# A change to a kernel

A Trainium2 kernel in raw Bass. Each change is traced through the code before it is run; then its result is given, and at the end why.

## The inputs

From the reference program:

~~~python
D_MODEL = 1024
BATCH = 1
SEQ = 512
DEPTH = 2
CTX_LEN = 256
GRID_W = 64
D_MIX = D_MODEL
ML_HEADS = 4
ML_DV = D_MIX // (2 * ML_HEADS)
ML_DK = ML_DV // 2
ML_CHUNK = 64
CONV_W = 5
NA_HEADS = 8
NA_DH = (D_MIX - ML_HEADS * ML_DV) // NA_HEADS
NA_WIN_H = 8
NA_WIN_W = 16
NA_QB = 16
NA_BAND_W = 2 * NA_WIN_W
ROPE_BASE = 10000.0
PEER_HEADS = 8
PEER_NKEYS = 128
PEER_EXPERTS = PEER_NKEYS * PEER_NKEYS
PEER_TOPK = 16
PEER_DKEY = 256
PEER_TB = 128
N_MOD = 6
ML_QK_W = 2 * ML_HEADS * ML_DK
ML_V_W = ML_HEADS * ML_DV
ML_G_W = 4 * ML_HEADS
NA_W = NA_HEADS * NA_DH
D_IN = ML_QK_W + 2 * ML_V_W + ML_G_W + 3 * NA_W
DEEPNORM_ALPHA = (2.0 * DEPTH) ** 0.25
DEEPNORM_BETA = (8.0 * DEPTH) ** -0.25
LN_EPS = 1e-5
kernel_name = 'hybrid_mlstm_natten_peer_dit'
_drawn_inputs = setup_inputs
def setup_inputs(seed: int = 0) -> dict:
    key = jax.random.key(seed)
    ks = jax.random.split(key, 20)
    f32 = jnp.float32
    def nrm(k, shape, scale):
        return scale * jax.random.normal(k, shape, f32)
    L = DEPTH
    gate_base = jnp.repeat(jnp.array([0.0, 3.0, 0.0, 3.0], f32), ML_HEADS)
    return {
        'x': nrm(ks[0], (BATCH, SEQ, D_MODEL), 1.0),
        'c': nrm(ks[1], (BATCH, D_MODEL), 1.0),
        'ctx': nrm(ks[2], (BATCH, CTX_LEN, D_MODEL), 1.0),
        'c_ctx': nrm(ks[3], (D_MODEL,), 1.0),
        'ada_w': nrm(ks[4], (L, D_MODEL, N_MOD * D_MODEL), D_MODEL ** -0.5),
        'ada_b': nrm(ks[5], (L, N_MOD * D_MODEL), 0.02),
        'w_in': nrm(ks[6], (L, D_MODEL, D_IN), D_MODEL ** -0.5),
        'b_gate': gate_base + nrm(ks[7], (L, ML_G_W), 0.1),
        'conv_w': nrm(ks[8], (L, CONV_W, ML_QK_W), CONV_W ** -0.5),
        'ml_norm_w': 1.0 + nrm(ks[9], (L, ML_V_W), 0.1),
        'na_rpb': nrm(ks[10], (L, NA_HEADS, 2 * NA_WIN_H - 1, 2 * NA_WIN_W - 1), 0.1),
        'w_out': nrm(ks[11], (L, D_MIX, D_MODEL), DEEPNORM_BETA * D_MIX ** -0.5),
        'ln1_w': 1.0 + nrm(ks[12], (L, D_MODEL), 0.1),
        'ln1_b': nrm(ks[13], (L, D_MODEL), 0.02),
        'peer_wq': nrm(ks[14], (L, D_MODEL, PEER_HEADS * PEER_DKEY), D_MODEL ** -0.5),
        'peer_keys': nrm(ks[15], (L, PEER_HEADS, 2, PEER_NKEYS, PEER_DKEY // 2), (PEER_DKEY // 2) ** -0.5),
        'peer_up': nrm(ks[16], (L, PEER_EXPERTS, D_MODEL), D_MODEL ** -0.5),
        'peer_down': nrm(ks[17], (L, PEER_EXPERTS, D_MODEL), DEEPNORM_BETA),
        'ln2_w': 1.0 + nrm(ks[18], (L, D_MODEL), 0.1),
        'ln2_b': nrm(ks[19], (L, D_MODEL), 0.02),
    }
def setup_inputs(seed=0):
    import zlib
    import numpy as np
    out = dict(_drawn_inputs(seed))
    spreads = {}
    factors = {'na_rpb': 4.967}
    for name, (base, spread) in spreads.items():
        noise = np.random.default_rng([zlib.crc32(name.encode()), seed]).standard_normal(out[name].shape)
        drawn = base * np.exp(spread * noise) if base else spread * noise
        out[name] = jnp.asarray(drawn.astype(out[name].dtype))
    for name, factor in factors.items():
        out[name] = (out[name] * factor).astype(out[name].dtype)
    return out
~~~

## The kernel

This version passes the check below. Parts that the changes do not touch are left out, as marked.

~~~python
from contextlib import ExitStack
import numpy as np
import concourse.bass as bass
from concourse import mybir
F32 = mybir.dt.float32
U32 = mybir.dt.uint32
BF16 = mybir.dt.bfloat16
ALU = mybir.AluOpType
ACT = mybir.ActivationFunctionType
AX = mybir.AxisListType
P = 128
D = 1024
KD = D // P
L = 2
CTX, SEQ = 256, 512
NT, NCT = (CTX + SEQ) // P, CTX // P
T = CTX + SEQ
GRID_W = 64
ROWS = SEQ // GRID_W
MLH, DV, DK = 4, 128, 64
NAH, DH = 8, 64
QB, BAND, WIN = 16, 32, 16
NBAND = GRID_W // QB
BAND_LO = [min(max(b * QB - WIN // 2, 0), GRID_W - BAND) for b in range(NBAND)]
LOC = ROWS * BAND
N_MOD = 6
SH1, SC1, G1, SH2, SC2, G2 = range(N_MOD)
D_IN = 3088
COL_ML, COL_V, COL_O, COL_G, COL_NQ, COL_NK, COL_NV = 0, 512, 1024, 1536, 1552, 2064, 2576
PH, NKEY, TOPK = 8, 128, 16
NEXP = NKEY * NKEY
ALPHA = (2.0 * L) ** 0.25
EPS = 1e-5
LOWEST = -3.0e38
MASKED = -1.0e30
RING = 8
EXP_AT, NORM_AT = 11, 14
LEAD = 2
C_ID, C_ROT, C_TRI, C_IOTA, C_KEEP, C_MASK, C_COS, C_SIN, C_END = 0, 128, 256, 512, 528, 528, 1552, 2064, 2576
def shape_constants():
# ... lines 41 to 51 left out
    for b in range(NBAND):
# ... lines 53 to 56 left out
        c[:, C_MASK + b * LOC:C_MASK + (b + 1) * LOC] = np.tile(np.where(ok, 0.0, MASKED), (1, ROWS))
# ... lines 58 to 63 left out
class Chain:
    def __init__(self, eng, sem, token=None):
        self.eng, self.sem, self.token, self.n = eng, sem, token, 0
    def link(self, ins):
        self.n += 1
        ins.then_inc(self.sem, 1)
        self.eng.wait_ge(self.sem, self.n)
        return ins
    def restart(self):
        self.eng.sem_inc(self.token, 1)
        self.eng.sem_clear(self.sem)
        self.n = 0
def proj_jobs(l):
# ... lines 77 to 82 left out
    def ml(c):
        out = [("M", c, "x", "a")]
        if q_ctx or c >= 2:
            out.append(("M", c, "c", "a"))
        return out
    jobs += ml(0) + ml(1) + [("X", 0, "x", "v")] + ml(2) + [("R", 0, "x", "v")] + ml(3) + [("R", 1, "x", "v")]
    for kind in "QK":
        for c in range(4):
            jobs.append((kind, c, "x", "va"[c % 2]))
            if q_ctx or kind == "K":
                jobs.append((kind, c, "c", "av"[c % 2]))
            if kind == "Q" and c < 2:
                jobs.append(("R", 2 + c, "x", "v"))
    for t in range(NT):
# ... lines 97 to 99 left out
    for n in range(2 * NBAND + NCT):
        jobs.append(("B", n, "x", "v"))
    return jobs
def f_start(i, t0):
    return max(i, t0)
OFF_F = [sum(6 - m for m in range(i)) * P for i in range(6)]
OFF_B = [0, 5 * P, 11 * P, 12 * P, 14 * P, 17 * P]
N_BLK = 21 * P
def at_f(i, j):
    return OFF_F[i] + (j - i) * P
def at_b(i, j):
    if i < NCT:
        return OFF_B[i] + ((j - NCT) * P if j >= NCT else 4 * P + j * P)
    return OFF_B[i] + (j - NCT) * P
def b_sources(j):
    return list(range(j, NCT)) if j < NCT else [0, 1] + list(range(j, NT))
def b_len(i, t0):
    if i < NCT:
        return SEQ + ((i + 1) * P if t0 == 0 else 0)
    return (i - 1) * P
def tile_spans(l):
    return [(0, 1), (1, 2), (2, NT - 1), (NT - 1, NT)] if l < L - 1 else [(0, NT - NCT - 1), (NT - NCT - 1, NT - NCT)]
def attention_jobs(l):
    return [(b, h) for b in range(NBAND + (NCT if l < L - 1 else 0)) for h in range(NAH)]
def last_job(jobs, kind):
    return max(n for n, j in enumerate(jobs) if j[0] == kind) + 1
def chunk_end(jobs, c):
    kind, i = "MQK"[c // 4], c % 4
    return max(n for n, j in enumerate(jobs) if j[:2] == (kind, i)) + 1
def ordinals(jobs):
    count, out = {"v": 0, "a": 0}, []
    for j in jobs:
        count[j[3]] += 1
        out.append(count[j[3]])
    return out
def build(nc, xin, cT, consts, ada_w, ada_b, w_in, wg, bg, convw, ml_norm_w, bias, w_out, ln1, wqT, keysT,
          updown, ln2, mod_d, negm_d, out):
    with ExitStack() as ctx:
        def sb(name, shape, dt=F32):
            return ctx.enter_context(nc.sbuf_tensor(name, shape, dt))
        X = sb("X", [P, NT, D])
        CN = sb("CN", [P, C_KEEP])
# ... lines 142 to 144 left out
        ARENA_W = 45900
        arena = sb("arena", [P, ARENA_W])
        ident = CN[:, C_ID:C_ID + P]
        rot = CN[:, C_ROT:C_ROT + P]
        iota = CN[:, C_IOTA:C_IOTA + TOPK]
        class Region:
            def __init__(self, at=0):
                self.at = at
            def __call__(self, *shape):
                n = int(np.prod(shape))
                v = arena[:, self.at:self.at + n]
                self.at += n
                assert self.at <= ARENA_W, self.at
                if len(shape) == 2:
                    return v.rearrange("p (a b) -> p a b", a=shape[0])
                if len(shape) == 3:
                    return v.rearrange("p (a b c) -> p a b c", a=shape[0], b=shape[1])
                return v
# ... lines 163 to 169 left out
        nk = r(4, T)
        vband_at = r.at
        vband = r(2 * NBAND + NCT, 512)
# ... lines 173 to 195 left out
        rt = r(2, 512)
        assert r.at <= vml_at + NT * MLH * (DV + 1)
        r = Region(wtok_at + KD * 512)
        li, lf, lnl, cum = [r(T)[0:8, :] for _ in range(4)]
        r = Region(vband_at)
        gF, gB, eF, eB, nMf, nMb = [r(T)[0:8, :] for _ in range(6)]
        r = Region(mixer_top)
        mixT = r(KD, T)
        H = r(NT, 512)
        stat = r(NT * MLH, 2)
        rstd = r(NT * MLH)
        bns = r(4, 6)
        den = r(2, 2)
        rden = r(2, 2)
        nwrow = r(512)
        heads_top = r.at
        negm = r(2, 2, T)
        WD = r(2, N_BLK)
        biasb = r(2, 4, LOC)
        prob = r(2, 512)
        probT = r(2, 512)
        nmax = r(2)
        rsum = r(2)
        rinv = r(2)
        masks = r(NBAND, LOC)
        r = Region()
        wo = r(KD, D)
        g1r = r(2, D)
        ln1r = r(2, D)
        tmp = r(2, D)
        lns = r(2, 2, 6)
        mv = r(2)
        sd = r(2)
        r = Region()
        wk = r(KD, 2 * PH * NKEY)
        wk_flat = wk.rearrange("p k n -> p (k n)")
# ... lines 232 to 264 left out
        ps = [ctx.enter_context(nc.psum_tensor(f"ps{i}", [P, 512], F32)) for i in range(8)]
        sems = {}
        def sem(name):
            if name not in sems:
                sems[name] = ctx.enter_context(nc.semaphore(name))
            return sems[name]
        barrier = sem("stage_barrier")
        bar_n = {}
        def meet(e, who):
            bar_n[who] = bar_n.get(who, 0) + 1
            e.drain()
            e.sem_inc(barrier, 1)
            e.wait_ge(barrier, 5 * bar_n[who])
            e.sem_inc(sem("stage_passed"), 1)
        def reset(e, who, scope, ch=None):
            if who == "dve":
                for name, x in sems.items():
                    if name.startswith(scope):
                        ins = e.sem_clear(x)
                ch.link(ins)
            meet(e, who)
# ... lines 286 to 289 left out
        def _(e):
# ... lines 291 to 306 left out
            for l in range(L):
# ... lines 308 to 315 left out
                def load_tok(n):
                    col = (COL_V, COL_O, COL_NV)[n]
                    e.dma_start(wtok[:, n % 2], wv[:, :, col:col + 512]).then_inc(sem(f"L.wtok_loaded{n % 2}"), 16)
# ... lines 319 to 328 left out
                e.wait_ge(sem("L.proj_mm"), last_job(jobs, "X"))
# ... lines 330 to 332 left out
                meet(e, "sp")
                e.dma_start(nwrow, ml_norm_w[l:l + 1, :].to_broadcast([P, 512])).then_inc(sem("L.nw_loaded"), 16)
                for h in range(MLH):
                    if h >= 2:
                        e.wait_ge(sem("L.arg_ready"), (h - 1) * NT)
                    for d in range(2):
                        e.dma_start(negm[:, h % 2, d, :], negm_d[l, d, h:h + 1, :].to_broadcast([P, T])).then_inc(sem(f"L.negm_loaded{h % 2}"), 16)
                e.dma_start(masks.rearrange("p a b -> p (a b)"), consts[:, C_MASK:C_MASK + NBAND * LOC]).then_inc(sem("L.masks_loaded"), 16)
                for n in range(2 * NBAND):
                    if n >= 2:
                        e.wait_ge(sem("L.bias_used"), 4 * (n - 1))
                    e.dma_start(biasb[:, n % 2], bias[l, n // 2][:, 4 * (n % 2):4 * (n % 2) + 4, :]).then_inc(sem(f"L.bias_loaded{n % 2}"), 16)
                meet(e, "sp")
                e.dma_start(wo[:], w_out[l].rearrange("(k p) n -> p k n", p=P)).then_inc(sem("L.wo_loaded"), 16)
# ... lines 347 to 354 left out
                def mod_row(dst, cnd, v, name):
                    e.dma_start(dst, mod_d[l, cnd:cnd + 1, v * D:(v + 1) * D].to_broadcast([P, D])).then_inc(sem(name), 16)
# ... lines 357 to 372 left out
        def _(e):
# ... lines 374 to 389 left out
            for l in range(L):
# ... lines 391 to 446 left out
                meet(e, "pe")
                for h in range(MLH):
                    o = (h % 2) * DK
                    for i in range(NT):
                        m = h * NT + i
                        if m >= 2:
                            e.wait_ge(sem("L.w_ready"), m - 1)
                        kk = mlqk[o:o + DK, 2 + h // 2, i * P:(i + 1) * P]
                        mm = e.matmul(ps[m % 2][:], kk, mlqk[o:o + DK, h // 2, CTX:T], start=True, stop=True)
                        if i < NCT and q_ctx:
                            mm = e.matmul(ps[2 + m % 2][:, 0:CTX], kk, mlqk[o:o + DK, h // 2, 0:CTX], start=True, stop=True)
                        mm.then_inc(sem("L.s_ready"), 1)
                    e.wait_ge(sem("L.w_ready"), (h + 1) * NT)
                    for j in range(t0, NT):
                        m = h * (NT - t0) + j - t0
                        if m >= 2:
                            e.wait_ge(sem("L.h_done"), m - 1)
                        bank = ps[4 + m % 2]
                        for d, src, at in ((0, list(range(j + 1)), at_f), (1, b_sources(j), at_b)):
                            for i in src:
                                mm = e.matmul(bank[:, d * (DV + 1):(d + 1) * (DV + 1)], WD[:, d, at(i, j):at(i, j) + P],
                                              vml[:, i, h, :], start=(i == src[0]), stop=(i == src[-1]))
                        mm.then_inc(sem("L.num_ready"), 1)
                for t in range(t0, NT):
                    e.wait_ge(sem("L.mlout"), t - t0 + 1)
                    if t >= t0 + 2:
                        e.wait_ge(sem("L.mlT_evac"), t - t0 - 1)
                    for h in range(MLH):
                        mm = e.transpose(ps[6 + t % 2][:, h * P:(h + 1) * P], H[:, t, h * P:(h + 1) * P], ident)
                    mm.then_inc(sem("L.mlT"), 1)
                att = attention_jobs(l)
                def scores(n):
                    b, h = att[n]
                    if n == 0:
                        e.wait_ge(sem("L.w_ready"), MLH * NT)
                    if n >= 2:
                        e.wait_ge(sem("L.p_exp"), n - 1)
                    o, c = (h % 2) * DH, h // 2
                    q = nq[o:o + DH, c, CTX + b * P:CTX + (b + 1) * P] if b < NBAND else nq[o:o + DH, c, (b - NBAND) * P:(b - NBAND + 1) * P]
                    if b < NBAND:
                        kb = nk[o:o + DH, c, CTX:T].rearrange("p (r w) -> p r w", w=GRID_W)[:, :, BAND_LO[b]:BAND_LO[b] + BAND]
                        e.matmul(ps[n % 2][:, 0:LOC], q, kb, start=True, stop=True)
                    e.matmul(ps[n % 2][:, LOC:512], q, nk[o:o + DH, c, 0:CTX], start=True, stop=True).then_inc(sem("L.s_att"), 1)
                def turn(n):
                    e.wait_ge(sem("L.p_ready"), n + 1)
                    if n >= 2:
                        e.wait_ge(sem("L.pT_ready"), n - 1)
                    for a in range(0 if att[n][0] < NBAND else 2, 4):
                        mm = e.transpose(ps[2 + n % 2][:, a * P:(a + 1) * P], prob[:, n % 2, a * P:(a + 1) * P], ident)
                    mm.then_inc(sem("L.pT_mm"), 1)
                def values(n):
                    b, h = att[n]
                    e.wait_ge(sem("L.pT_ready"), n + 1)
                    if n == 0:
                        e.wait_ge(sem("L.h_done"), MLH * (NT - t0))
                    if n >= 2:
                        e.wait_ge(sem("L.o_att"), n - 1)
                    first = 0 if b < NBAND else 2
                    for a in range(first, 4):
                        vt = 2 * b + a if a < 2 else 2 * NBAND + a - 2
                        mm = e.matmul(ps[4 + n % 2][:, 0:P], vband[:, vt, (h // 2) * P:(h // 2 + 1) * P],
                                      probT[:, n % 2, a * P:(a + 1) * P], start=(a == first), stop=(a == 3))
                    mm.then_inc(sem("L.o_mm"), 1)
                for n in range(len(att) + 2):
                    if n < len(att):
                        scores(n)
                    if 1 <= n <= len(att):
                        turn(n - 1)
                    if n >= 2:
                        values(n - 2)
                meet(e, "pe")
                e.wait_ge(sem("L.wo_loaded"), 16)
                for t in range(t0, NT):
                    m = t - t0
                    if m >= 4:
                        e.wait_ge(sem("L.y_read"), m - 3)
                    for hf in range(2):
                        for k in range(KD):
                            mm = e.matmul(ps[2 * (m % 4) + hf][:], mixT[:, k, t * P:(t + 1) * P], wo[:, k, hf * 512:(hf + 1) * 512],
                                          start=(k == 0), stop=(k == KD - 1))
                    mm.then_inc(sem("L.y_ready"), 1)
                meet(e, "pe")
                e.wait_ge(sem("L.keys_loaded"), 16)
                for n in range(4 * PH):
# ... lines 531 to 535 left out
                    for k in range(4):
                        mm = e.matmul(ps[n % 8][:, k * P:(k + 1) * P], wqs[:, c, (4 * j + k) * P:(4 * j + k + 1) * P], keys[:, c, :], start=True, stop=True)
                    mm.then_inc(sem("L.wk_mm"), 1)
                meet(e, "pe")
                nt = NT - t0
                def turn_u(t):
                    e.wait_ge(sem("L.u_ready"), t + 1)
                    for k in range(KD):
                        mm = e.transpose(ps[4 + k // 4][:, (k % 4) * P:(k % 4 + 1) * P], u_next[:, k * P:(k + 1) * P], ident)
                    mm.then_inc(sem("L.uT_mm"), 1)
                def key_scores(unit, h, lead):
                    if lead < 2 or unit >= 1:
                        e.wait_ge(sem("L.route_read"), unit + 2 - lead)
                    bank = ps[2 + (unit % 2 if lead == 2 else 0)]
                    for k in range(KD):
                        mm = e.matmul(bank[:, 0:2 * NKEY], uTs[:, k, :], wk_flat[:, bass.ds(h * (2 * NKEY) + k * (2 * PH * NKEY), 2 * NKEY)],
                                      start=(k == 0), stop=(k == KD - 1))
                    mm.then_inc(sem("L.key_mm"), 1)
                def weigh(n, k):
                    e.wait_ge(sem("L.diag_ready"), n + (k + 1))
                    for hf in range(2):
                        mm = e.matmul(ps[hf][:], diag[:, k % 2, :], ring[:, k % RING, D + hf * 512:D + (hf + 1) * 512],
                                      start=False, stop=False, skip_group_check=True)
                    mm.then_inc(sem("L.slot_done"), 1)
# ... lines 560 to 595 left out
        def _(e):
# ... lines 597 to 600 left out
            for l in range(L):
# ... lines 602 to 605 left out
                def silu(c):
                    e.wait_ge(sem("L.conv_done"), c + 1)
                    if c >= 2:
                        e.wait_ge(sem("L.rope_done"), c - 1)
                    if q_ctx or c >= 2:
                        e.activation(mlqk[:, c, 0:CTX], cvs[:, c % 2, 0:CTX], ACT.Silu).then_inc(sem("L.silu_ctx"), 1)
                    e.activation(ysil[:, c % 2, :], cvs[:, c % 2, 260:772], ACT.Silu).then_inc(sem("L.silu_done"), 1)
                done = 0
                for n, (kind, i, part, ev) in enumerate(jobs):
# ... lines 615 to 635 left out
                    elif kind == "Q":
# ... lines 637 to 639 left out
                        else:
                            ins = e.activation(nq[:, i, 0:CTX], bank[:, 0:CTX], ACT.Copy, scale=DH ** -0.5)
                    elif kind == "K":
                        ins = e.activation(nk[:, i, tc], bank[:, 0:width], ACT.Copy)
                    elif kind == "V":
                        ins = e.activation(vml[:, i, :, 0:DV], bank[:, :].rearrange("p (h d) -> p h d", h=MLH), ACT.Copy)
                    elif kind == "O":
                        ins = e.activation(sigo[:, i, :], bank[:], ACT.Sigmoid)
                    ins.then_inc(sem("L.proj_evac_a"), 1)
                    done += 1
                    if kind == "G" and i == 1 and part == "c":
                        e.wait_ge(sem("L.proj_evac_a"), done)
                        ch.link(e.activation(lnl, lf, ACT.Abs))
                        ch.link(e.activation(lnl, lnl, ACT.Exp, scale=-1.0))
                        e.activation(lnl, lnl, ACT.Ln, bias=1.0).then_inc(sem("L.ln_done"), 1)
                        e.wait_ge(sem("L.negm_ready"), 2)
                        ch.link(e.activation(eF, eF, ACT.Exp, scale=-1.0))
                        e.activation(eB, eB, ACT.Exp, scale=-1.0).then_inc(sem("L.gates_done"), 1)
                    if kind == "M" and i >= 1 and (part == "c" or (not q_ctx and i < 2)):
                        silu(i - 1)
                        if i == 3:
                            silu(3)
                meet(e, "act")
                for h in range(MLH):
                    for i in range(NT):
                        m = h * NT + i
                        e.wait_ge(sem("L.arg_ready"), m + 1)
                        fa, fn = at_f(i, f_start(i, t0)), (NT - f_start(i, t0)) * P
                        ch.link(e.activation(WD[:, 0, fa:fa + fn], WD[:, 0, fa:fa + fn], ACT.Exp))
                        ba, bn = OFF_B[i], b_len(i, t0)
                        e.activation(WD[:, 1, ba:ba + bn], WD[:, 1, ba:ba + bn], ACT.Exp).then_inc(sem("L.decay_ready"), 1)
                e.wait_ge(sem("L.h_done"), MLH * (NT - t0))
                e.wait_ge(sem("eps_set"), 1)
                e.activation(rstd[:, t0 * MLH:], stat[:, t0 * MLH:, 1], ACT.Sqrt, bias=epsc[:, 0:1]).then_inc(sem("L.hsd"), 1)
                for t in range(t0, NT):
                    e.wait_ge(sem("L.mlT"), t - t0 + 1)
                    e.activation(mixT[:, 0:MLH, t * P:(t + 1) * P], ps[6 + t % 2][:, :].rearrange("p (h t) -> p h t", h=MLH), ACT.Copy).then_inc(sem("L.mlT_evac"), 1)
                att = attention_jobs(l)
                for n in range(len(att) + 1):
                    if n < len(att):
                        b, h = att[n]
                        a0 = 0 if b < NBAND else LOC
                        e.wait_ge(sem("L.nmax_ready"), n + 1)
                        if n >= 2:
                            e.wait_ge(sem("L.pT_mm"), n - 1)
                        e.activation(prob[:, n % 2, a0:512], ps[n % 2][:, a0:512], ACT.Exp, bias=nmax[:, n % 2:n % 2 + 1],
                                     accum_out=rsum[:, n % 2:n % 2 + 1]).then_inc(sem("L.p_exp"), 1)
                    if n >= 1:
                        m = n - 1
                        a0 = 0 if att[m][0] < NBAND else LOC
                        e.wait_ge(sem("L.pT_mm"), m + 1)
                        if m >= 2:
                            e.wait_ge(sem("L.o_mm"), m - 1)
                        e.activation(probT[:, m % 2, a0:512], ps[2 + m % 2][:, a0:512], ACT.Copy).then_inc(sem("L.pT_ready"), 1)
                meet(e, "act")
                for t in range(t0, NT):
                    e.wait_ge(sem("L.var1"), t - t0 + 1)
                    e.activation(sd[:, 0:1], mv[:, 1:2], ACT.Sqrt, bias=epsc[:, 0:1]).then_inc(sem("L.sd1"), 1)
                meet(e, "act")
                for n in range(0, 4 * PH, 2):
                    c = n // 2
                    e.wait_ge(sem("L.wk_mm"), n + 1)
                    e.activation(wk[:, 0:4, c * NKEY:(c + 1) * NKEY], ps[n % 8][:, :].rearrange("p (k n) -> p k n", k=4), ACT.Copy).then_inc(sem("L.wk_evac_a"), 1)
                meet(e, "act")
                nt = NT - t0
                def keep_uT(t):
                    e.wait_ge(sem("L.uT_mm"), t + 1)
                    e.sem_inc(sem("act_token"), 1)
                    e.wait_ge(sem("L.key_mm"), t * PH)
                    e.sem_inc(sem("act_token"), 1)
                    for j in range(2):
                        ins = e.activation(uTs[:, 4 * j:4 * j + 4, :], ps[4 + j][:, :].rearrange("p (k n) -> p k n", k=4), ACT.Copy)
                    ins.then_inc(sem("L.uT_ready"), 1)
                def gate_exp(un):
                    e.wait_ge(sem("L.route_done"), un + 1)
                    e.sem_inc(sem("act_token"), 1)
                    e.activation(gate_all[:, bass.ds(un * TOPK, TOPK)], gate_all[:, bass.ds(un * TOPK, TOPK)], ACT.Exp).then_inc(sem("L.gexp"), 1)
                def unit(un, route):
                    for k in range(TOPK):
                        e.wait_ge(sem("L.dot_done"), un * TOPK + (k + 1))
                        e.activation(acts[:, k:k + 1], dots[:, k:k + 1], ACT.Gelu_apprx_tanh).then_inc(sem("L.act_done"), 1)
                        if k == EXP_AT and route:
                            gate_exp(un + LEAD)
                def tile(t, more):
                    with e.Fori(0, PH - LEAD) as h:
                        unit(t * PH + h, True)
                    if more:
                        keep_uT(t + 1)
                    with e.Fori(0, LEAD) as h:
                        unit(t * PH + h + (PH - LEAD), more)
                    e.wait_ge(sem("L.var2"), t + 1)
                    e.activation(sd2[:, 0:1], mv2[:, 1:2], ACT.Sqrt, bias=epsc[:, 0:1]).then_inc(sem("L.sd2"), 1)
                e.wait_ge(sem("L.uT_mm"), 1)
                for j in range(2):
# ... lines 734 to 787 left out
        def _(e):
# ... lines 789 to 791 left out
            for n in range(24):
                e.wait_ge(sem("mod_mm"), n + 1)
                one = 1.0 if (n % 12) // 2 in (SC1, SC2) else 0.0
                e.scalar_tensor_tensor(out=modrow[0:2, n * 512:(n + 1) * 512], in0=ps[n % 4][0:2, :], scalar=one,
                                       in1=adab[0:2, n * 512:(n + 1) * 512], op0=ALU.add, op1=ALU.add).then_inc(sem("mod_row"), 1)
            e.wait_ge(sem("modcol_t"), L)
            for l in range(L):
                e.tensor_copy(modcol[:, l].rearrange("p a b -> p (a b)"), ps[4 + l][:, 0:2 * N_MOD * KD])
            meet(e, "dve")
            for l in range(L):
# ... lines 802 to 823 left out
                def gates():
# ... lines 825 to 827 left out
                    for g, F, nM, back in ((gF, eF, nMf, False), (gB, eB, nMb, True)):
# ... lines 829 to 838 left out
                        ch.link(e.tensor_tensor(F, F, cum, ALU.add))
                        e.tensor_scalar(nM, cum, -1.0, None, ALU.mult).then_inc(sem("L.negm_ready"), 1)
                        e.wait_ge(sem("L.negm_ready"), 2 if back else 1)
                for n, (kind, i, part, ev) in enumerate(jobs):
# ... lines 843 to 901 left out
                def apply(h, i):
# ... lines 903 to 908 left out
                    SX, SC = ps[m % 2], ps[2 + m % 2]
# ... lines 910 to 912 left out
                    work.append((1, OFF_B[i], SX, 0, SEQ if i < NCT else (i - 1) * P))
                    if i < NCT and q_ctx:
                        work.append((0, at_f(i, i), SC, i * P, (NCT - i) * P))
                        work.append((1, OFF_B[i] + SEQ, SC, 0, (i + 1) * P))
                    for d, wa, S, sa, n in work:
                        ins = e.scalar_tensor_tensor(out=WD[:, d, wa:wa + n], in0=S[:, sa:sa + n], scalar=DK ** -0.5, in1=WD[:, d, wa:wa + n], op0=ALU.mult, op1=ALU.mult)
                    ins.then_inc(sem("L.w_ready"), 1)
                gc = gcol.rearrange("p (a t r) -> p a t r", a=4, t=NT)
                for h in range(MLH):
                    e.wait_ge(sem(f"L.negm_loaded{h % 2}"), 32 * (h // 2 + 1))
                    if h >= 1:
# ... lines 924 to 929 left out
                    for j in range(t0, NT):
                        m = h * (NT - t0) + j - t0
                        bank = ps[4 + m % 2]
                        e.wait_ge(sem("L.num_ready"), m + 1)
                        o = (2 * NT + j) * 8 + h
                        dn = bank[:, DV:2 * DV + 2:DV + 1]
                        ch.link(e.scalar_tensor_tensor(out=den[:, 1, :], in0=dn, scalar=-1.0, in1=gcol[:, o:o + NT * 8 + 5:NT * 8 + 4], op0=ALU.mult, op1=ALU.max))
                        ch.link(e.tensor_tensor(den[:, 0, :], dn, den[:, 1, :], ALU.max))
                        ch.link(e.reciprocal(rden[:, 0, :], den[:, 0, :]))
                        Hj = H[:, j, h * DV:(h + 1) * DV]
                        ch.link(e.tensor_scalar(Hj, bank[:, 0:DV], rden[:, 0, 0:1], None, ALU.mult))
                        ch.link(e.scalar_tensor_tensor(out=Hj, in0=bank[:, DV + 1:2 * DV + 1], scalar=rden[:, 0, 1:2], in1=Hj, op0=ALU.mult, op1=ALU.add))
                        ch.link(e.bn_stats(bns[:, 0, :], Hj))
                        e.bn_aggr(stat[:, j * MLH + h, :], bns[:, 0, :]).then_inc(sem("L.h_done"), 1)
                e.wait_ge(sem("L.hsd"), 1)
                e.wait_ge(sem("L.nw_loaded"), 16)
                ch.link(e.reciprocal(rstd[:, t0 * MLH:], rstd[:, t0 * MLH:]))
                for t in range(t0, NT):
                    for h in range(MLH):
                        n = t * MLH + h
                        ins = e.tensor_scalar(H[:, t, h * DV:(h + 1) * DV], H[:, t, h * DV:(h + 1) * DV], stat[:, n, 0:1], rstd[:, n:n + 1], ALU.subtract, ALU.mult)
                    ch.link(ins)
                    ch.link(e.tensor_tensor(H[:, t, :], H[:, t, :], nwrow, ALU.mult))
                    e.tensor_tensor(H[:, t, :], H[:, t, :], sigo[:, t, :], ALU.mult).then_inc(sem("L.mlout"), 1)
                att = attention_jobs(l)
                for n in range(len(att) + 2):
                    if n < len(att):
                        b, h = att[n]
                        a0 = 0 if b < NBAND else LOC
                        e.wait_ge(sem("L.s_att"), n + 1)
                        if n >= 2:
                            e.wait_ge(sem("L.p_exp"), n - 1)
                        if b < NBAND:
                            half = 2 * b + h // 4
                            e.wait_ge(sem("L.bias_ready"), half + 1)
                            e.tensor_tensor(ps[n % 2][:, 0:LOC], ps[n % 2][:, 0:LOC], biasb[:, half % 2, h % 4, :], ALU.add).then_inc(sem("L.bias_used"), 1)
                            e.wait_ge(sem("L.bias_used"), n + 1)
                        e.tensor_reduce(nmax[:, n % 2:n % 2 + 1], ps[n % 2][:, a0:512], AX.X, ALU.max, negate=True).then_inc(sem("L.nmax_ready"), 1)
                    if 1 <= n <= len(att):
                        m = n - 1
                        a0 = 0 if att[m][0] < NBAND else LOC
                        e.wait_ge(sem("L.p_exp"), m + 1)
                        ch.link(e.reciprocal(rinv[:, m % 2:m % 2 + 1], rsum[:, m % 2:m % 2 + 1]))
                        e.tensor_scalar(prob[:, m % 2, a0:512], prob[:, m % 2, a0:512], rinv[:, m % 2:m % 2 + 1], None, ALU.mult).then_inc(sem("L.p_ready"), 1)
                    if n >= 2:
                        m = n - 2
                        b, h = att[m]
                        o = (h % 2) * DH
                        e.wait_ge(sem("L.o_mm"), m + 1)
                        src = ps[4 + m % 2][o:o + DH, 0:P]
                        if b < NBAND:
                            dst = mixT[o:o + DH, 4 + h // 2, CTX:T].rearrange("p (r w) -> p r w", w=GRID_W)[:, :, b * QB:(b + 1) * QB]
                            src = src.rearrange("p (r c) -> p r c", r=ROWS)
                        else:
                            dst = mixT[o:o + DH, 4 + h // 2, (b - NBAND) * P:(b - NBAND + 1) * P]
                        e.tensor_copy(dst, src).then_inc(sem("L.o_att"), 1)
                meet(e, "dve")
                e.wait_ge(sem("L.row1_loaded"), 48)
                for t in range(t0, NT):
                    m = t - t0
                    w = tmp[:, m % 2, :]
                    e.wait_ge(sem("L.y_ready"), m + 1)
# ... lines 992 to 995 left out
                    e.wait_ge(sem("L.y_read"), m + 1)
                    ch.link(e.scalar_tensor_tensor(out=w, in0=X[:, t, :], scalar=ALPHA, in1=w, op0=ALU.mult, op1=ALU.add))
                    e.bn_stats(lns[:, 0, 0, :], w[:, 0:512])
                    ch.link(e.bn_stats(lns[:, 0, 1, :], w[:, 512:D]))
                    e.bn_aggr(mv, lns[:, 0].rearrange("p a b -> p (a b)")).then_inc(sem("L.var1"), 1)
                    e.wait_ge(sem("L.var1"), m + 1)
                    e.wait_ge(sem("L.sd1"), m + 1)
                    ch.link(e.reciprocal(sd[:, 1:2], sd[:, 0:1]))
                    ch.link(e.tensor_scalar(w, w, mv[:, 0:1], sd[:, 1:2], ALU.subtract, ALU.mult))
                    ch.link(e.tensor_tensor(w, w, ln1r[:, 0, :], ALU.mult))
                    ch.link(e.tensor_tensor(X[:, t, :], w, ln1r[:, 1, :], ALU.add))
                meet(e, "dve")
                for n in range(1, 4 * PH, 2):
# ... lines 1009 to 1012 left out
                if True:
                    nt = NT - t0
                    u_before = 0 if l == 0 else PH * NT
                    UN = TOPK
                    def route(un, bank=2):
                        e.wait_ge(sem("L.key_mm"), un + 1)
                        e.sem_inc(sem("L.dve_token"), 1)
                        S = [ps[bank][:, hf * NKEY:(hf + 1) * NKEY] for hf in range(2)]
# ... lines 1021 to 1067 left out
                        e.tensor_tensor(eidx_all[:, bass.ds(un * UN, UN)], e1[:, 0, :], e1[:, 1, :], ALU.add)
                        e.tensor_scalar(gate_all[:, bass.ds(un * UN, UN)], tt, tt[:, 0:1], None, ALU.subtract).then_inc(sem("L.route_done"), 1)
                        e.wait_ge(sem("L.route_done"), un + 1)
                        yield
                    def stage_index(un, half):
                        e.tensor_copy(idx16[:, 8 * half:8 * half + 8], eidx_all[:, bass.ds(un * UN + 8 * half, 8)]).then_inc(sem("L.idx_ready"), 1)
                    def gate_norm(un):
                        e.wait_ge(sem("L.gexp"), un + 1)
                        e.sem_inc(sem("dve_token"), 1)
                        g = gate_all[:, bass.ds(un * TOPK, TOPK)]
                        lc.link(e.tensor_reduce(gsum[:, 0:1], g, AX.X, ALU.add))
                        lc.link(e.reciprocal(gsum[:, 1:2], gsum[:, 0:1]))
                        lc.link(e.tensor_scalar(g, g, gsum[:, 1:2], None, ALU.mult))
                    def make_diag(un, k):
                        e.wait_ge(sem("L.act_done"), un * UN + (k + 1))
                        e.wait_ge(sem("L.slot_done"), un * UN + (k - 1 + RING))
                        e.tensor_scalar(diag[:, k % 2, :], ident, acts[:, k:k + 1], gate_all[:, bass.ds(un * UN + k, 1)], ALU.mult, ALU.mult).then_inc(sem("L.diag_ready"), 1)
                    def unit(un, route_next):
                        lc.restart()
                        steps = route(un + LEAD) if route_next else iter(())
                        for k in range(TOPK):
                            e.wait_ge(sem(f"rows{k % RING}"), un * 32 + (32 * u_before + 16 * (k // RING + 1)))
                            e.tensor_tensor_reduce(prod[:, k % 2, :], ring[:, k % RING, 0:D], u, 1.0, 0.0, ALU.mult, ALU.add, dots[:, k:k + 1]).then_inc(sem("L.dot_done"), 1)
                            if k >= 1:
                                make_diag(un, k - 1)
# ... lines 1093 to 1101 left out
                    def modulate(t):
                        e.wait_ge(sem("L.uT_mm"), t)
                        e.sem_inc(sem("dve_token"), 1)
                        lc.link(e.tensor_tensor(u_next, X[:, bass.ds(t + t0, 1), :].rearrange("p a d -> p (a d)"), sc2r, ALU.mult))
                        e.tensor_tensor(u_next, u_next, sh2r, ALU.add).then_inc(sem("L.u_ready"), 1)
                    def tile(t, more, static_first, late):
                        xt = X[:, bass.ds(t + t0, 1), :]
# ... lines 1109 to 1142 left out
                    lc.link(e.tensor_tensor(u_next, X[:, t0, :], sc2r, ALU.mult))
                    e.tensor_tensor(u_next, u_next, sh2r, ALU.add).then_inc(sem("L.u_ready"), 1)
                    e.wait_ge(sem("L.u_ready"), 1)
                    for h in range(LEAD):
# ... lines 1147 to 1162 left out
def kernel(**inputs):
# ... lines 1164 to 1169 left out
    def inp(name, a):
        a = _np.ascontiguousarray(a)
        arrays[f"in_{name}"] = a
        return nc.dram_tensor(f"in_{name}", a.shape, _mybir.dt.from_np(a.dtype), kind="ExternalInput").ap()
# ... lines 1174 to 1185 left out
    args = [
# ... lines 1187 to 1201 left out
        nc.dram_tensor("mod_rows", (L, 2, N_MOD * D), _mybir.dt.float32).ap(),
        nc.dram_tensor("negm_rows", (L, 2, MLH, T), _mybir.dt.float32).ap(),
        nc.dram_tensor("out_0", (1, SEQ, D), _mybir.dt.float32, kind="ExternalOutput").ap(),
# ... lines 1205 to 1209 left out
~~~

## The check

Each version is built for the chip and then run in the instruction-level simulator with its race detector on. The run must end, and the outputs must be finite and agree with the reference within bounds. A version can fail by a data race, a semaphore race, a deadlock, NaN or inf, wrong values, a read of memory that it has not written, or a refusal by the build. The simulator fills memory that was never written with NaN and refuses most reads of bytes that still belong to an earlier tile. The race detector takes semaphore waits and drains, with what follows from them, as order. Queue order serves between TensorE's matmuls and transposes, except in the row-tile case below; on another engine it does not order a compute instruction's write after an earlier compute instruction's read, whatever the distance. It also counts as data races, when nothing orders them, two engines on one PSUM bank and 32-partition quadrant, reads included; two matmuls from different row tiles of one tiling mode into one bank and quadrant; and two Pool instructions in which different Q7 cores both read or both write the same 16 partitions, the cores being counted from each operand's start partition. A wait on an engine's compute instruction covers its earlier compute instructions. Most reads of SBUF or PSUM bytes last written under another tensor's name are refused, padding included.

## Change 1, to the kernel above

~~~diff
--- before.py
+++ after.py
@@ -121,6 +121,12 @@
     return [(0, 1), (1, 2), (2, NT - 1), (NT - 1, NT)] if l < L - 1 else [(0, NT - NCT - 1), (NT - NCT - 1, NT - NCT)]
 def attention_jobs(l):
     return [(b, h) for b in range(NBAND + (NCT if l < L - 1 else 0)) for h in range(NAH)]
+SCORE_SLOTS = 3
+OUT_BANK = (3, 6)
+TURN_LAG, VALUES_LAG, KEEP_LAG = 2, 3, 4
+def mlstm_tile_at(n, lag, tiles):
+    k = (n - lag) // 2
+    return k if (n - lag) % 2 == 0 and 0 <= k < tiles else None
 def last_job(jobs, kind):
     return max(n for n, j in enumerate(jobs) if j[0] == kind) + 1
 def chunk_end(jobs, c):
@@ -212,11 +218,11 @@
         negm = r(2, 2, T)
         WD = r(2, N_BLK)
         biasb = r(2, 4, LOC)
-        prob = r(2, 512)
+        prob = r(SCORE_SLOTS, 512)
         probT = r(2, 512)
-        nmax = r(2)
-        rsum = r(2)
-        rinv = r(2)
+        nmax = r(SCORE_SLOTS)
+        rsum = r(SCORE_SLOTS)
+        rinv = r(SCORE_SLOTS)
         masks = r(NBAND, LOC)
         r = Region()
         wo = r(KD, D)
@@ -467,53 +473,55 @@
                                 mm = e.matmul(bank[:, d * (DV + 1):(d + 1) * (DV + 1)], WD[:, d, at(i, j):at(i, j) + P],
                                               vml[:, i, h, :], start=(i == src[0]), stop=(i == src[-1]))
                         mm.then_inc(sem("L.num_ready"), 1)
-                for t in range(t0, NT):
-                    e.wait_ge(sem("L.mlout"), t - t0 + 1)
-                    if t >= t0 + 2:
-                        e.wait_ge(sem("L.mlT_evac"), t - t0 - 1)
-                    for h in range(MLH):
-                        mm = e.transpose(ps[6 + t % 2][:, h * P:(h + 1) * P], H[:, t, h * P:(h + 1) * P], ident)
-                    mm.then_inc(sem("L.mlT"), 1)
                 att = attention_jobs(l)
                 def scores(n):
                     b, h = att[n]
-                    if n == 0:
-                        e.wait_ge(sem("L.w_ready"), MLH * NT)
-                    if n >= 2:
-                        e.wait_ge(sem("L.p_exp"), n - 1)
+                    if n >= SCORE_SLOTS:
+                        e.wait_ge(sem("L.p_exp"), n - SCORE_SLOTS + 1)
+                    bank = ps[n % SCORE_SLOTS]
                     o, c = (h % 2) * DH, h // 2
                     q = nq[o:o + DH, c, CTX + b * P:CTX + (b + 1) * P] if b < NBAND else nq[o:o + DH, c, (b - NBAND) * P:(b - NBAND + 1) * P]
                     if b < NBAND:
                         kb = nk[o:o + DH, c, CTX:T].rearrange("p (r w) -> p r w", w=GRID_W)[:, :, BAND_LO[b]:BAND_LO[b] + BAND]
-                        e.matmul(ps[n % 2][:, 0:LOC], q, kb, start=True, stop=True)
-                    e.matmul(ps[n % 2][:, LOC:512], q, nk[o:o + DH, c, 0:CTX], start=True, stop=True).then_inc(sem("L.s_att"), 1)
+                        e.matmul(bank[:, 0:LOC], q, kb, start=True, stop=True)
+                    e.matmul(bank[:, LOC:512], q, nk[o:o + DH, c, 0:CTX], start=True, stop=True).then_inc(sem("L.s_att"), 1)
                 def turn(n):
                     e.wait_ge(sem("L.p_ready"), n + 1)
+                    if n == 0:
+                        e.wait_ge(sem("L.h_done"), MLH * (NT - t0))
                     if n >= 2:
                         e.wait_ge(sem("L.pT_ready"), n - 1)
                     for a in range(0 if att[n][0] < NBAND else 2, 4):
-                        mm = e.transpose(ps[2 + n % 2][:, a * P:(a + 1) * P], prob[:, n % 2, a * P:(a + 1) * P], ident)
+                        mm = e.transpose(ps[4 + n % 2][:, a * P:(a + 1) * P], prob[:, n % SCORE_SLOTS, a * P:(a + 1) * P], ident)
                     mm.then_inc(sem("L.pT_mm"), 1)
                 def values(n):
                     b, h = att[n]
                     e.wait_ge(sem("L.pT_ready"), n + 1)
-                    if n == 0:
-                        e.wait_ge(sem("L.h_done"), MLH * (NT - t0))
                     if n >= 2:
                         e.wait_ge(sem("L.o_att"), n - 1)
                     first = 0 if b < NBAND else 2
                     for a in range(first, 4):
                         vt = 2 * b + a if a < 2 else 2 * NBAND + a - 2
-                        mm = e.matmul(ps[4 + n % 2][:, 0:P], vband[:, vt, (h // 2) * P:(h // 2 + 1) * P],
+                        mm = e.matmul(ps[OUT_BANK[n % 2]][:, 0:P], vband[:, vt, (h // 2) * P:(h // 2 + 1) * P],
                                       probT[:, n % 2, a * P:(a + 1) * P], start=(a == first), stop=(a == 3))
                     mm.then_inc(sem("L.o_mm"), 1)
-                for n in range(len(att) + 2):
+                def turn_mlstm(k):
+                    e.wait_ge(sem("L.mlout"), k + 1)
+                    if k >= 1:
+                        e.wait_ge(sem("L.mlT_evac"), k)
+                    for h in range(MLH):
+                        mm = e.transpose(ps[7][:, h * P:(h + 1) * P], H[:, t0 + k, h * P:(h + 1) * P], ident)
+                    mm.then_inc(sem("L.mlT"), 1)
+                for n in range(len(att) + VALUES_LAG):
                     if n < len(att):
                         scores(n)
-                    if 1 <= n <= len(att):
-                        turn(n - 1)
-                    if n >= 2:
-                        values(n - 2)
+                    if TURN_LAG <= n < len(att) + TURN_LAG:
+                        turn(n - TURN_LAG)
+                    if n >= VALUES_LAG:
+                        values(n - VALUES_LAG)
+                    k = mlstm_tile_at(n, 4, NT - t0)
+                    if k is not None:
+                        turn_mlstm(k)
                 meet(e, "pe")
                 e.wait_ge(sem("L.wo_loaded"), 16)
                 for t in range(t0, NT):
@@ -671,26 +679,29 @@
                 e.wait_ge(sem("L.h_done"), MLH * (NT - t0))
                 e.wait_ge(sem("eps_set"), 1)
                 e.activation(rstd[:, t0 * MLH:], stat[:, t0 * MLH:, 1], ACT.Sqrt, bias=epsc[:, 0:1]).then_inc(sem("L.hsd"), 1)
-                for t in range(t0, NT):
-                    e.wait_ge(sem("L.mlT"), t - t0 + 1)
-                    e.activation(mixT[:, 0:MLH, t * P:(t + 1) * P], ps[6 + t % 2][:, :].rearrange("p (h t) -> p h t", h=MLH), ACT.Copy).then_inc(sem("L.mlT_evac"), 1)
                 att = attention_jobs(l)
-                for n in range(len(att) + 1):
+                for n in range(len(att) + TURN_LAG):
                     if n < len(att):
                         b, h = att[n]
                         a0 = 0 if b < NBAND else LOC
                         e.wait_ge(sem("L.nmax_ready"), n + 1)
-                        if n >= 2:
-                            e.wait_ge(sem("L.pT_mm"), n - 1)
-                        e.activation(prob[:, n % 2, a0:512], ps[n % 2][:, a0:512], ACT.Exp, bias=nmax[:, n % 2:n % 2 + 1],
-                                     accum_out=rsum[:, n % 2:n % 2 + 1]).then_inc(sem("L.p_exp"), 1)
-                    if n >= 1:
-                        m = n - 1
+                        if n >= SCORE_SLOTS:
+                            e.wait_ge(sem("L.pT_mm"), n - SCORE_SLOTS + 1)
+                        s = n % SCORE_SLOTS
+                        e.activation(prob[:, s, a0:512], ps[s][:, a0:512], ACT.Exp, bias=nmax[:, s:s + 1],
+                                     accum_out=rsum[:, s:s + 1]).then_inc(sem("L.p_exp"), 1)
+                    if n >= TURN_LAG:
+                        m = n - TURN_LAG
                         a0 = 0 if att[m][0] < NBAND else LOC
                         e.wait_ge(sem("L.pT_mm"), m + 1)
                         if m >= 2:
                             e.wait_ge(sem("L.o_mm"), m - 1)
-                        e.activation(probT[:, m % 2, a0:512], ps[2 + m % 2][:, a0:512], ACT.Copy).then_inc(sem("L.pT_ready"), 1)
+                        e.activation(probT[:, m % 2, a0:512], ps[4 + m % 2][:, a0:512], ACT.Copy).then_inc(sem("L.pT_ready"), 1)
+                    k = mlstm_tile_at(n, 5, NT - t0)
+                    if k is not None:
+                        t = t0 + k
+                        e.wait_ge(sem("L.mlT"), k + 1)
+                        e.activation(mixT[:, 0:MLH, t * P:(t + 1) * P], ps[7][:, :].rearrange("p (h t) -> p h t", h=MLH), ACT.Copy).then_inc(sem("L.mlT_evac"), 1)
                 meet(e, "act")
                 for t in range(t0, NT):
                     e.wait_ge(sem("L.var1"), t - t0 + 1)
@@ -941,10 +952,11 @@
                         ch.link(e.scalar_tensor_tensor(out=Hj, in0=bank[:, DV + 1:2 * DV + 1], scalar=rden[:, 0, 1:2], in1=Hj, op0=ALU.mult, op1=ALU.add))
                         ch.link(e.bn_stats(bns[:, 0, :], Hj))
                         e.bn_aggr(stat[:, j * MLH + h, :], bns[:, 0, :]).then_inc(sem("L.h_done"), 1)
-                e.wait_ge(sem("L.hsd"), 1)
-                e.wait_ge(sem("L.nw_loaded"), 16)
-                ch.link(e.reciprocal(rstd[:, t0 * MLH:], rstd[:, t0 * MLH:]))
-                for t in range(t0, NT):
+                def head_norm(t):
+                    if t == t0:
+                        e.wait_ge(sem("L.hsd"), 1)
+                        e.wait_ge(sem("L.nw_loaded"), 16)
+                        ch.link(e.reciprocal(rstd[:, t0 * MLH:], rstd[:, t0 * MLH:]))
                     for h in range(MLH):
                         n = t * MLH + h
                         ins = e.tensor_scalar(H[:, t, h * DV:(h + 1) * DV], H[:, t, h * DV:(h + 1) * DV], stat[:, n, 0:1], rstd[:, n:n + 1], ALU.subtract, ALU.mult)
@@ -952,31 +964,36 @@
                     ch.link(e.tensor_tensor(H[:, t, :], H[:, t, :], nwrow, ALU.mult))
                     e.tensor_tensor(H[:, t, :], H[:, t, :], sigo[:, t, :], ALU.mult).then_inc(sem("L.mlout"), 1)
                 att = attention_jobs(l)
-                for n in range(len(att) + 2):
+                for n in range(len(att) + KEEP_LAG):
+                    s = n % SCORE_SLOTS
                     if n < len(att):
                         b, h = att[n]
                         a0 = 0 if b < NBAND else LOC
                         e.wait_ge(sem("L.s_att"), n + 1)
-                        if n >= 2:
-                            e.wait_ge(sem("L.p_exp"), n - 1)
+                        if n >= SCORE_SLOTS:
+                            e.wait_ge(sem("L.p_exp"), n - SCORE_SLOTS + 1)
                         if b < NBAND:
                             half = 2 * b + h // 4
                             e.wait_ge(sem("L.bias_ready"), half + 1)
-                            e.tensor_tensor(ps[n % 2][:, 0:LOC], ps[n % 2][:, 0:LOC], biasb[:, half % 2, h % 4, :], ALU.add).then_inc(sem("L.bias_used"), 1)
+                            e.tensor_tensor(ps[s][:, 0:LOC], ps[s][:, 0:LOC], biasb[:, half % 2, h % 4, :], ALU.add).then_inc(sem("L.bias_used"), 1)
                             e.wait_ge(sem("L.bias_used"), n + 1)
-                        e.tensor_reduce(nmax[:, n % 2:n % 2 + 1], ps[n % 2][:, a0:512], AX.X, ALU.max, negate=True).then_inc(sem("L.nmax_ready"), 1)
+                        e.tensor_reduce(nmax[:, s:s + 1], ps[s][:, a0:512], AX.X, ALU.max, negate=True).then_inc(sem("L.nmax_ready"), 1)
                     if 1 <= n <= len(att):
                         m = n - 1
                         a0 = 0 if att[m][0] < NBAND else LOC
                         e.wait_ge(sem("L.p_exp"), m + 1)
-                        ch.link(e.reciprocal(rinv[:, m % 2:m % 2 + 1], rsum[:, m % 2:m % 2 + 1]))
-                        e.tensor_scalar(prob[:, m % 2, a0:512], prob[:, m % 2, a0:512], rinv[:, m % 2:m % 2 + 1], None, ALU.mult).then_inc(sem("L.p_ready"), 1)
-                    if n >= 2:
-                        m = n - 2
+                        s = m % SCORE_SLOTS
+                        ch.link(e.reciprocal(rinv[:, s:s + 1], rsum[:, s:s + 1]))
+                        e.tensor_scalar(prob[:, s, a0:512], prob[:, s, a0:512], rinv[:, s:s + 1], None, ALU.mult).then_inc(sem("L.p_ready"), 1)
+                    k = mlstm_tile_at(n, 2, NT - t0)
+                    if k is not None:
+                        head_norm(t0 + k)
+                    if n >= KEEP_LAG:
+                        m = n - KEEP_LAG
                         b, h = att[m]
                         o = (h % 2) * DH
                         e.wait_ge(sem("L.o_mm"), m + 1)
-                        src = ps[4 + m % 2][o:o + DH, 0:P]
+                        src = ps[OUT_BANK[m % 2]][o:o + DH, 0:P]
                         if b < NBAND:
                             dst = mixT[o:o + DH, 4 + h // 2, CTX:T].rearrange("p (r w) -> p r w", w=GRID_W)[:, :, b * QB:(b + 1) * QB]
                             src = src.rearrange("p (r c) -> p r c", r=ROWS)
~~~

### Trace

1. The hunks in order.
 - Constants: `SCORE_SLOTS = 3`, `OUT_BANK = (3, 6)`, lags 2, 3, 4, and `mlstm_tile_at`.
 - Arena: `prob`, `nmax`, `rsum`, `rinv` go from 2 to 3 slots; `masks` moves up.
 - PE: the mLSTM transpose loop moves into the attention loop on ps[7]. Scores use ps[0..2], `turn` uses ps[4..5], `values` uses ps[3]/ps[6]. The n == 0 wait on `L.w_ready` goes, and the `L.h_done` wait moves into `turn`.
 - ACT: exp uses three slots, the `probT` copy lags by 2, and the `mixT` copy from ps[7] sits at n = 5 + 2k.
 - DVE: `head_norm` runs at n = 2 + 2k, scores use three slots, and the output copy lags by 4.

2. Space. Growth is 512 + 3 words, 2060 bytes per partition. From `mixT` to `nwrow`: 6144 + 3072 + 48 + 24 + 24 + 4 + 4 + 512 = 9832 words. The rest: 3072 + 5376 + 2048 + 1536 + 1024 + 9 + 1024 = 14089. So `mixer_top` may be at most 45900 - 23921 = 21979. Its value is in left-out lines. The visible names that live through the stage give mlqk 3072, vml 3096, sigo 3072, nq 3072, nk 3072, vband 5120 and gcol 192, 20696 in all. That leaves about 1283 words, unless an unseen item takes them. `masks` starts at an odd word, which is still element-aligned for fp32. A small risk remains.

3. Trip ranges with len = 48 (l = 0) and 32 (l = 1). PE `turn` runs for n = 2..len+1 and `values` for n = 3..len+2; the loop ends at len+2. ACT copies at n = 2..len+1. DVE keeps at n = 4..len+3. Each handles jobs 0..len-1. The mLSTM tiles: six at l = 0, with the last at DVE n = 12, PE n = 14, ACT n = 15; four at l = 1. Odd differences give None. All are covered.

4. Can scores(0) overwrite banks still read by `apply`, now that its wait is gone? Just before the numerators of h = 3, PE executes `e.wait_ge(sem("L.w_ready"), (h + 1) * NT)`, which is 24 = MLH*NT. All `apply` reads of ps[0..3] are therefore over before scores(0..2) and values(0) in ps[3]. ps[4] and ps[5] held numerators; turn(0) waits for `L.h_done` = MLH*(NT-t0), whose last increment covers every numerator read. turn(1) follows it in PE order. ps[6] and ps[7] have no user in the printed stage before this, and `meet` drains what came earlier.

5. Row tiles. With two slots, jobs n and n-2 had equal head parity; with three, n and n-3 differ. scores(0) uses rows 0-63 and scores(3) rows 64-127, both in ps[0]. The Trainium skill's PSUM page says different row tiles may not access one bank together and leaves the order to software. Before scores(3) stands `e.wait_ge(sem("L.p_exp"), 1)`; exp(0) waited for `L.nmax_ready` 1, and that reduce for `L.s_att` 1, the completion of scores(0). The second matmul of one job has the same `o` as the first. The last mLSTM score matmuls used rows 64-127, and the wait of step 4 orders them. This is ordered.

6. Score-slot reuse at n = 3, slot 0. Reduce(3) overwrites nmax[0], which exp(0) read: DVE waits `L.p_exp` 1. Exp(3) overwrites prob[0] and rsum[0]: ACT waits `L.pT_mm` 1, turn(0) waited `L.p_ready` 1, and that increment sits on the tensor_scalar after the linked reciprocal that read rsum[0]. At n = 20, slot 2, the values are `p_exp` 18 and `pT_mm` 18, both naming job 17. The slots match.

7. rinv is a write after a read on DVE, where queue order does not count for the detector. reciprocal(3) writes rinv[0], read by tensor_scalar(0). DVE waits `L.p_exp` 4; exp(3) waited `pT_mm` 1, turn(0) waited `p_ready` 1, the increment of that tensor_scalar. The chain closes it. The in-place `prob` write has the same chain.

8. Two-slot buffers. turn(m) into ps[4 + m % 2] waits `pT_ready` m-1, the copy of m-2. Copy(m) into probT waits `o_mm` m-1, values(m-2). values(m) into its OUT_BANK waits `o_att` m-1, keep(m-2). For m = 2 each wait is 1 and names job 0. Banks {0,1,2}, {4,5}, {3,6}, {7} are disjoint, so no collision between roles.

9. Does `head_norm` lose an order? At t0 it waits `L.hsd` 1, and ACT issued that after `L.h_done` reached its total, so DVE's unlinked `bn_aggr` writes of `stat` are ordered. The reciprocal of rstd is linked before all tiles. The last of four tensor_scalars is linked, covering the earlier ones, and the `nwrow` product is linked. `mlout` k+1 names tile t0+k. PE waits for it, and for k >= 1 for `mlT_evac` k before rewriting ps[7]. ACT's copy waits `mlT` k+1. `mixT` rows 0..3 are ACT's and 4..7 DVE's.

10. Deadlock by hand.
 - n = 0, 1: scores, reduces and exps pass; DVE normalises job 0 at n = 1.
 - n = 2: PE scores(2), then turn(0) on `p_ready` 1; ACT exp(2), copy(0). DVE reduce(2), normalise(1), head_norm(t0), with `hsd` already issued ahead of exp(0).
 - n = 3: PE scores(3), turn(1) on `p_ready` 2, values(0) on `pT_ready` 1.
 - n = 4: PE turn(2) on `p_ready` 3 from DVE n = 3, values(1) on `pT_ready` 2 from ACT n = 3, mLSTM tile 0 on `mlout` 1 from DVE n = 2. DVE keep(0) on `o_mm` 1.
 - n = 5: PE values(2) on `o_att` 1 from DVE n = 4; ACT copy(3) on `o_mm` 2 from PE n = 4, then `mlT` 1.
 - n = 6: PE turn_mlstm(1) on `mlT_evac` 1 from ACT n = 5 and `mlout` 2 from DVE n = 4.

11. In general, PE trip n needs ACT and DVE only up to trip n-1. DVE trip n needs scores(n), exp(n-1) and values(n-4). ACT trip n needs reduce(n) and turn(n-2), which follows scores(n) and needs `p_ready` n-1 from DVE trip n-1. No cycle. At the end, n = len+2, values(len-1) needs `o_att` len-2 from DVE trip len+1, whose `o_mm` len-2 came at PE trip len. It drains.

12. Bias. `bias_used` still rises once per banded job in order, so DVE's n+1 and SP's 4*(n-1) hold. The Pool lines behind `L.bias_ready` are left out, but they work on `biasb` and `masks` under unchanged names. The semaphores keep one incrementing engine each. Contents and accumulation groups are unchanged: `values` starts at `first`, and context jobs use columns 256..511 throughout.

13. Weighing: no fault found. The riskiest new access is scores(n) rewriting the bank of job n-3 from the other row tile; `e.wait_ge(sem("L.p_exp"), n - SCORE_SLOTS + 1)` closes it. The remaining doubt is the arena total with unseen items. The forecast is a pass.

Verdict before the run: it passes the check (chance of passing: 90 in 100).

### Result

The version passed the check.

## Why change 1 passed

A near version failed with a data race:

~~~text
PsumBankConflict: PSUM bank conflict (core 0): DVE READ(ps6) and the earlier PE WRITE(ps6) both use PSUM bank 6, partitions 0-31, and nothing orders them: the earlier instruction is PE instruction #994 and engine DVE is only synchronized with PE instructions through #986.
Prior Instruction I-1527 :  PE Matmult out=[dt.float32@ps6_set+128:[[512, 128], [1, 128]]] in=[dt.float32@arena_set+43968:[[45900, 128], [1, 128]], dt.float32@arena_set+13824:[[45900, 128], [1, 128]]] start_tensor_calc=False stop_tensor_calc=True tile_size=(128, 128) tile_position=(0, 0)  update:S[L.o_mm]++1
[cut]
~~~

From that version to this one:

~~~diff
--- before.py
+++ after.py
@@ -122,5 +122,6 @@
 def attention_jobs(l):
     return [(b, h) for b in range(NBAND + (NCT if l < L - 1 else 0)) for h in range(NAH)]
-SCORE_SLOTS = 4
+SCORE_SLOTS = 3
+OUT_BANK = (3, 6)
 TURN_LAG, VALUES_LAG, KEEP_LAG = 2, 3, 4
 def mlstm_tile_at(n, lag, tiles):
@@ -502,5 +503,5 @@
                     for a in range(first, 4):
                         vt = 2 * b + a if a < 2 else 2 * NBAND + a - 2
-                        mm = e.matmul(ps[6][:, (n % 2) * P:(n % 2 + 1) * P], vband[:, vt, (h // 2) * P:(h // 2 + 1) * P],
+                        mm = e.matmul(ps[OUT_BANK[n % 2]][:, 0:P], vband[:, vt, (h // 2) * P:(h // 2 + 1) * P],
                                       probT[:, n % 2, a * P:(a + 1) * P], start=(a == first), stop=(a == 3))
                     mm.then_inc(sem("L.o_mm"), 1)
@@ -993,5 +994,5 @@
                         o = (h % 2) * DH
                         e.wait_ge(sem("L.o_mm"), m + 1)
-                        src = ps[6][o:o + DH, (m % 2) * P:(m % 2 + 1) * P]
+                        src = ps[OUT_BANK[m % 2]][o:o + DH, 0:P]
                         if b < NBAND:
                             dst = mixT[o:o + DH, 4 + h // 2, CTX:T].rearrange("p (r w) -> p r w", w=GRID_W)[:, :, b * QB:(b + 1) * QB]
~~~

The output banks were the easiest place to break. DVE at trip n runs keep(n-4) after `L.o_mm` reaches n-3. PE may then already be in values(n-3), because that job's wait on `L.o_att` names only keep(n-5). So keep(m) and values(m+1) can overlap freely. The line that makes this safe is `OUT_BANK = (3, 6)`, used as `ps[OUT_BANK[n % 2]][:, 0:P]` by the writer and `ps[OUT_BANK[m % 2]]` by the reader. Neighbouring jobs use different banks. Jobs m and m+2 share one, and values(m+2) waits for `L.o_att` m+1, which is keep(m).

The near version put both parities in column halves of `ps[6]`. Its message names a DVE read and a PE write of bank 6. The PE instruction writes at `ps6_set+128`, the odd half, and increments `L.o_mm`. The pair is therefore likely keep of an even job against values of the next. The deciding rule stands in the check and on the PSUM page: two engines collide per bank and quadrant, even on disjoint columns. With `SCORE_SLOTS = 4`, scores would also occupy `ps[3]`; three slots free it for the second output bank.

On a chip. No chip run of this version is shown, and a pass in the simulator leaves that open.

The trace in hindsight. The forecast was right. Step 8 decided it: values(m) waits for keep(m-2) before reusing its bank. It says only "values(m) into its OUT_BANK" and does not spell out keep(m) beside values(m+1), the pair that the near version likely hit; its disjoint banks {3,6} still cover it.

Step 2 left `mixer_top` open and took its lower part from visible names. The near message supports that sum: 43968 as `probT` slot 1, a = 3, with `prob` at four slots gives 43968 - 896 - 22376 = 20696. The passing total is then 20696 + 23921 = 44617, below 45900. The pass settles the space doubt. Step 12 rested on left-out Pool lines for the bias.

To carry over. When a software pipeline gains lag between a PSUM writer and its reader on another engine, list which neighbouring jobs may overlap and give them different banks; column halves of one bank do not separate a PE write from a DVE read.
